# A change to a kernel

A Trainium2 kernel in Tile. Each change is traced through the code before it is run; then its result is given, and at the end why.

## The inputs

From the reference program:

~~~python
D_MODEL = 1024
BATCH = 1
SEQ = 1024
DEPTH = 1
CTX_LEN = 256
GRID_W = 64
N_MIXERS = 3
ALPHA = (2 * DEPTH) ** 0.25
BETA = (8 * DEPTH) ** -0.25
LN_EPS = 1e-6
RMS_EPS = 1e-6
N_MOD = 6
FFN_HIDDEN = -(-8 * D_MODEL // (3 * 256)) * 256
POOL_WINDOWS = (2, 4, 8, 16)
N_POOL_GROUPS = len(POOL_WINDOWS)
POOL_GROUP_DIM = D_MODEL // N_POOL_GROUPS
HGRN_HEAD_DIM = 128
HGRN_HEADS = D_MODEL // HGRN_HEAD_DIM
HGRN_CHUNK = 64
NA_HEAD_DIM = 64
NA_HEADS = D_MODEL // NA_HEAD_DIM
NA_ROWS = 8
NA_COLS = 16
NA_QBLOCK = 16
NA_KBAND = 32
N_POOL_LAYERS = len(range(0, DEPTH, N_MIXERS))
N_HGRN_LAYERS = len(range(1, DEPTH, N_MIXERS))
N_NA_LAYERS = len(range(2, DEPTH, N_MIXERS))
DEPTH_2 = 2
EPS = 1e-6
DA_HEADS = 8
DA_QK_DIM = 64
DA_V_DIM = 2 * DA_QK_DIM
DA_WIDTH = DA_HEADS * DA_V_DIM
Q_BLOCK = 128
ML_HEADS = 4
ML_QK_DIM = 128
ML_V_DIM = 256
ML_WIDTH = ML_HEADS * ML_V_DIM
ML_CHUNK = 128
CONV_WIDTH = 4
SG_GROUPS = 8
SG_CHUNK = 128
SG_WIDTH = 2 * D_MODEL
def setup_inputs(seed=0):
    out = dict(first_inputs(seed))
    for name, value in second_inputs(seed + 1).items():
        if name != "x":
            out[name + "_2"] = value
    return out
def setup_inputs(seed=0):
    import zlib
    import numpy as np
    out = dict(_drawn_inputs(seed))
    spreads = {}
    factors = {'pool_scale': 8.0,
     'l0_b_igate_2': 64.0,
     'l0_conv_b_2': 4.337,
     'l0_lambda_k2_2': 7.049,
     'l1_sg_norm_g_2': 3.525}
    for name, (base, spread) in spreads.items():
        noise = np.random.default_rng([zlib.crc32(name.encode()), seed]).standard_normal(out[name].shape)
        drawn = base * np.exp(spread * noise) if base else spread * noise
        out[name] = __import__('jax').numpy.asarray(drawn.astype(out[name].dtype))
    for name, factor in factors.items():
        out[name] = (out[name] * factor).astype(out[name].dtype)
    return out
~~~

## The kernel

This version passes the check below. Parts that the changes do not touch are left out, as marked.

~~~python
import math
from contextlib import ExitStack
import numpy as np
import concourse.bacc as bacc
import concourse.bass as bass
import concourse.tile as tile
from concourse import mybir
from concourse.bass_utils import run_bass_kernel_spmd
F32 = mybir.dt.float32
F32R = mybir.dt.float32r
BF16 = mybir.dt.bfloat16
AF = mybir.ActivationFunctionType
# ... lines 13 to 16 left out
P = 128
S = 1024
D = 1024
KD = D // P
NT = S // P
F = 2816
NF = F // P
ALPHA = 2.0 ** 0.25
EPS = 1e-6
WINDOWS = (2, 4, 8, 16)
PAD = 8
LAM_INIT = 0.8 - 0.6 * math.exp(-0.3 * 0)
# ... lines 29 to 41 stand in the diff
        cnt = np.clip(t + hi + 1, 0, S) - np.clip(t - lo, 0, S)
        a[:, C_FAC + g * NT:C_FAC + (g + 1) * NT] = (w / cnt).reshape(NT, P).T
# ... lines 44 to 53 stand in the diff
    dbg = dbg or {}
    const = es.enter_context(tc.tile_pool(name="const", bufs=1))
    dram = es.enter_context(tc.tile_pool(name="dram", bufs=1, space=DRAM))
    htp = es.enter_context(tc.tile_pool(name="htp", bufs=1))
    wp = es.enter_context(tc.tile_pool(name="wp", bufs=2))
    ps = es.enter_context(tc.tile_pool(name="ps", bufs=2, space=PSUM))
    def dtile(name, shape):
        if name in dbg:
            return dbg[name]
        return dram.tile(shape, F32, name=name, tag=name)
    x2_d = dtile("x2_d", [S, D])
    h1_d = dtile("h1_d", [S, D])
    y0_d = dtile("y0_d", [2048, S])
# ... lines 67 to 83 stand in the diff
        def __init__(self, name):
            self.hi = [htp.tile([P, KD, 512], F32R, name=f"{name}_hi{h}", tag=f"hi{h}") for h in range(2)]
            self.lo = [htp.tile([P, KD, 512], F32R, name=f"{name}_lo{h}", tag=f"lo{h}") for h in range(2)]
    def load_w(srcs, scale=None):
        hi = wp.tile([P, KD, 256], F32R, name="whi", tag="whi")
        lo = wp.tile([P, KD, 256], F32R, name="wlo", tag="wlo")
        for kk in range(2):
            raw = wp.tile([P, 4, 256], F32, name="wraw", tag="wraw", bufs=3)
            c0 = 0
            for s in srcs:
                c = s.shape[1]
                nc.sync.dma_start(
                    out=raw[:, :, c0:c0 + c],
                    in_=s[kk * 512:(kk + 1) * 512, :].rearrange("(k p) c -> p k c", p=P))
                c0 += c
            ksl = slice(kk * 4, kk * 4 + 4)
            nc.scalar.activation(out=hi[:, ksl, :], in_=raw, func=AF.Copy)
            nc.vector.tensor_tensor(out=lo[:, ksl, :], in0=raw, in1=hi[:, ksl, :].bitcast(F32), op=ALU.subtract)
        return hi, lo
    def load_wo(src, j, scale=None, row=None):
        hi = wp.tile([P, 2, D], F32R, name="wohi", tag="whi")
        lo = wp.tile([P, 2, D], F32R, name="wolo", tag="wlo")
        for b in range(2):
            raw = wp.tile([P, D], F32, name="wraw", tag="wraw", bufs=3)
            nc.sync.dma_start(out=raw, in_=src[(2 * j + b) * P:(2 * j + b + 1) * P, :])
            if row is not None:
                nc.gpsimd.tensor_tensor(out=raw, in0=raw, in1=row, op=ALU.mult)
            if scale is None:
                nc.scalar.activation(out=hi[:, b, :], in_=raw, func=AF.Copy)
                nc.vector.tensor_tensor(out=lo[:, b, :], in0=raw, in1=hi[:, b, :].bitcast(F32), op=ALU.subtract)
            else:
                sc = scale(2 * j + b)
                nc.scalar.activation(out=hi[:, b, :], in_=raw, func=AF.Identity, scale=sc)
                nc.vector.scalar_tensor_tensor(out=lo[:, b, :], in0=raw, scalar=sc, in1=hi[:, b, :].bitcast(F32),
                                               op0=ALU.mult, op1=ALU.subtract)
        return hi, lo
    def t_unit(o, w, c0, ht, half, c=P):
        whi, wlo = w
# ... lines 122 to 126 left out
    def n_unit(o, w, ht, t):
        whi, wlo = w
        h, ts = t // 4, slice((t % 4) * P, (t % 4 + 1) * P)
# ... lines 130 to 136 left out
            o = ps.tile([P, 2, 256], F32, name="mm", tag="mm")
# ... lines 138 to 140 left out
    def split_into(ht, t, src, tmp, pool_lo):
        h, ts = t // 4, slice((t % 4) * P, (t % 4 + 1) * P)
        for d in range(2):
            tp = ps.tile([P, 4, P], F32, name="tp", tag="x")
            for k in range(4):
                nc.tensor.transpose(tp[:, k, :], src[:, (4 * d + k) * P:(4 * d + k + 1) * P], ident)
            ksl = slice(4 * d, 4 * d + 4)
            hi, lo = ht.hi[h][:, ksl, ts], ht.lo[h][:, ksl, ts]
            if d in pool_lo:
                f = tmp[:, d * 512:(d + 1) * 512].rearrange("p (k t) -> p k t", k=4)
                nc.scalar.activation(out=f, in_=tp, func=AF.Copy)
                nc.scalar.activation(out=hi, in_=f, func=AF.Copy)
                nc.gpsimd.tensor_tensor(out=lo, in0=f, in1=hi.bitcast(F32), op=ALU.subtract)
            else:
                nc.scalar.activation(out=hi, in_=tp, func=AF.Copy)
# ... lines 156 to 171 stand in the diff
    put_rows(R_CB, v1(A["l0_conv_b_2"]))
# ... lines 173 to 199 stand in the diff
            nmod[0] += 1
            for kk in range(2):
                nc.sync.dma_start(out=m[:, 4 * kk:4 * kk + 4, :],
                                  in_=mw[kk * 512:(kk + 1) * 512, ch * D + j * 512:ch * D + (j + 1) * 512]
                                  .rearrange("(k p) c -> p k c", p=P))
            return m
        def mod_cols(ch, bias, name):
            o = ps.tile([P, KD], F32, name="mc", tag="mm")
            for j in range(2):
                m = mod_piece(ch, j)
                for b in range(4):
                    for k in range(KD):
                        nc.tensor.matmul(o[:, 4 * j + b:4 * j + b + 1], lhsT=m[:, k, b * P:(b + 1) * P],
                                         rhs=s_c[:, k:k + 1], start=(k == 0), stop=(k == KD - 1))
# ... lines 214 to 243 stand in the diff
                step *= 2
                cur = win
            ws = cur[:, PAD - lo:PAD - lo + S]
            ed = st.tile([P, 16], F32, name="ed", bufs=2)
            cc = C_CNT + g * 16
            nc.vector.tensor_tensor(out=ed[:, :8], in0=xT[:, PAD:PAD + 8], in1=cst[:, cc:cc + 8], op=ALU.mult)
            nc.vector.tensor_tensor(out=ed[:, 8:], in0=xT[:, PAD + S - 8:PAD + S], in1=cst[:, cc + 8:cc + 16],
                                    op=ALU.mult)
            body = xT[:, PAD:PAD + S]
            nc.vector.scalar_tensor_tensor(out=body, in0=body, scalar=-float(w), in1=ws, op0=ALU.mult, op1=ALU.add)
            nc.vector.tensor_tensor(out=body[:, :8], in0=ed[:, :8], in1=ws[:, :8], op=ALU.add)
            nc.vector.tensor_tensor(out=body[:, S - 8:], in0=ed[:, 8:], in1=ws[:, S - 8:], op=ALU.add)
        pw = wp.tile([P, KD, 256], F32, name="pw", tag="wlo")
        nc.sync.dma_start(out=pw, in_=A["pool_w"][0].rearrange("g (k p) d -> p (g k) d", p=P))
        for g, w in enumerate(WINDOWS):
            nc.vector.tensor_scalar(out=r4[:, 0, g * 256:(g + 1) * 256], in0=r4[:, 0, g * 256:(g + 1) * 256],
                                    scalar1=1.0 / w, scalar2=None, op0=ALU.mult)
        for b in range(KD):
# ... lines 262 to 288 stand in the diff
                nc.vector.bn_stats(out=bs[:, i, :], in_=x[:, i * 512:(i + 1) * 512])
# ... lines 290 to 305 stand in the diff
                    gs = slice(g * 256, (g + 1) * 256)
                    yf = st.tile([P, 256], F32, name="yf", bufs=2)
                    nc.scalar.activation(out=yf, in_=y[:, gs], func=AF.Identity,
                                         scale=cst[:, C_FAC + g * NT + t:C_FAC + g * NT + t + 1])
                    nc.vector.scalar_tensor_tensor(out=a[:, gs], in0=a[:, gs], scalar=ALPHA, in1=yf,
                                                   op0=ALU.mult, op1=ALU.add)
            else:
                nc.vector.scalar_tensor_tensor(out=a, in0=a, scalar=ALPHA, in1=y, op0=ALU.mult, op1=ALU.add)
            mv = const.tile([P, 2], F32, name="mv", bufs=2)
# ... lines 315 to 320 stand in the diff
                for k in range(4):
                    nc.tensor.transpose(tp[:, k, :], a[:, (4 * d + k) * P:(4 * d + k + 1) * P], ident)
# ... lines 323 to 351 stand in the diff
                    t_unit(og, wg, b * P, ht, half)
                    sg = ff.tile([P, 512], F32, name="sg", bufs=2)
                    nc.scalar.activation(out=sg, in_=og, func=AF.Silu)
                    ou = ps.tile([P, 512], F32, name="mm", tag="mm")
                    t_unit(ou, wu, b * P, ht, half)
                    nc.vector.tensor_tensor(out=sg, in0=sg, in1=ou, op=ALU.mult)
                    nc.scalar.activation(out=ph[:, hs], in_=sg, func=AF.Copy)
# ... lines 359 to 384 stand in the diff
                        nc.tensor.matmul(o[:, ds_], lhsT=ph[:, ts], rhs=wlo[:, b, ds_], start=False, stop=False)
                    for d in range(2):
                        ds_ = slice(d * 512, (d + 1) * 512)
# ... lines 388 to 394 stand in the diff
                nmr = const.tile([P, 1], F32, name="nmr", bufs=2)
                nc.vector.scalar_tensor_tensor(out=nmr, in0=mv[:, 0:1], scalar=-1.0, in1=mv[:, 1:2],
                                               op0=ALU.mult, op1=ALU.mult)
# ... lines 398 to 408 stand in the diff
                A["l0_post_g_2"], x2_d, A["l1_pre_g_2"], h1_d, (hh := HT("ho")))
    ht = hh
    odd_mixer(tc, locals())
    out_product(tc, locals(), "o1", y1_d, A["l1_w_out_2"], None, A["l1_post_g_2"], h1_d, None, out, None)
    es.close()
def pre_norm(nc, const, junk, rsqrt, hn, split_into, ht, t, a, grow, tmp, pool_lo):
    ss = const.tile([P, 1], F32, name="ss", bufs=2)
    nc.scalar.activation(out=junk, in_=a, func=AF.Square, accum_out=ss)
    nc.vector.tensor_scalar(out=ss, in0=ss, scalar1=1.0 / D, scalar2=EPS, op0=ALU.mult, op1=ALU.add)
    rsqrt(ss, ss)
    nc.vector.scalar_tensor_tensor(out=hn, in0=a, scalar=ss, in1=grow, op0=ALU.mult, op1=ALU.mult)
    split_into(ht, t, hn, tmp, pool_lo)
def even_mixer(tc, L):
    nc = tc.nc
    A, ht, ps, const, dram, cols, ident, identb, maskb, upper = (
        L[n] for n in ("A", "ht", "ps", "const", "dram", "cols", "ident", "identb", "maskb", "upper"))
    load_w, t_unit, n_product, rsqrt, bcast, junk, wp = (
        L[n] for n in ("load_w", "t_unit", "n_product", "rsqrt", "bcast", "junk", "wp"))
# ... lines 427 to 439 stand in the diff
        nc.sync.dma_start(out=gb[0:4, :], in_=A["l0_b_igate_2"].rearrange("(h o) -> h o", o=1))
        nc.sync.dma_start(out=gb[4:8, :], in_=A["l0_b_fgate_2"].rearrange("(h o) -> h o", o=1))
        gtmp = ev.tile([P, 2048], F32, name="gtmp", tag="og")
        gts = gtmp[0:8, 0:S]
        for half in range(2):
            o = ps.tile([P, 512], F32, name="mm", tag="mm")
            t_unit(o[0:8, :], (gwh, gwl), 0, ht, half, c=8)
            nc.vector.tensor_scalar(out=gts[:, half * 512:(half + 1) * 512], in0=o[0:8, :], scalar1=gb,
                                    scalar2=None, op0=ALU.add)
        nc.gpsimd.dma_start(out=gt_d, in_=gts)
        R = 32
# ... lines 451 to 460 left out
        tp = ps.tile([P, R], F32, name="tp", tag="x")
# ... lines 462 to 504 left out
        mc = const.tile([R, 2], F32, name="mc2")
# ... lines 506 to 516 left out
        tp = ps.tile([P, 3, R], F32, name="tp", tag="x")
# ... lines 518 to 538 left out
            o = ps.tile([P, 512], F32, name="mm", tag="mm")
# ... lines 540 to 559 left out
        for pair in range(4):
            vn = ev.tile([P, NT, 257], F32, name="vn", tag="vn")
            zs = ev.tile([P, NT, 256], F32, name="zs", tag="zs")
            for hh in range(2):
# ... lines 564 to 572 left out
                if hh == 0:
                    wz = load_w([w_in[:, E_Z + pair * 256:E_Z + (pair + 1) * 256]])
                    def ev_z(pr, o):
                        th = ev.tile([P, 2, 256], F32, name="th", tag="th", bufs=2)
# ... lines 577 to 581 left out
                yn = ev.tile([P, NT, P], F32, name="yn", tag="yn", bufs=1)
                for ib in range(2):
                    ob = ps.tile([P, 4, P], F32, name="ob", tag="x")
                    for ii in range(4):
# ... lines 586 to 612 left out
                        for j0 in range(0, i + 1, 4):
                            j1 = min(j0 + 4, i + 1)
                            tp = ps.tile([P, 4, P], F32, name="tp", tag="x")
# ... lines 616 to 623 left out
                    for ii in range(4):
                        nc.scalar.activation(out=junk[:, 0:P], in_=ob[:, ii, :], func=AF.Square, accum_out=ss[:, ii:ii + 1])
                    nc.vector.reciprocal(out=ri, in_=s0[:, 0, 4 * ib:4 * ib + 4])
                    nc.vector.tensor_tensor(out=ss, in0=ss, in1=ri, op=ALU.mult)
                    nc.vector.tensor_tensor(out=ss, in0=ss, in1=ri, op=ALU.mult)
                    nc.vector.tensor_scalar(out=ss, in0=ss, scalar1=1.0 / P, scalar2=EPS, op0=ALU.mult, op1=ALU.add)
                    rsqrt(fa, ss)
                    nc.vector.tensor_tensor(out=fa, in0=fa, in1=ri, op=ALU.mult)
                    for ii in range(4):
                        t = 4 * ib + ii
                        nc.vector.scalar_tensor_tensor(out=yn[:, t, :], in0=ob[:, ii, :], scalar=fa[:, ii:ii + 1],
                                                       in1=zs[:, t, hh * P:(hh + 1) * P], op0=ALU.mult, op1=ALU.mult)
                    tp = ps.tile([P, 4, P], F32, name="tp", tag="x")
                    for ii in range(4):
# ... lines 638 to 644 stand in the diff
            for i in range(2):
                blk = i * 4 + h
                xp = ev.tile([P, S + 4], F32, name="xp", tag=f"f{i}")
                nc.vector.memset(xp[:, 0:3], 0.0)
                for half in range(2):
                    o = ps.tile([P, 512], F32, name="mm", tag="mm")
                    t_unit(o, wqk, i * P, ht, half)
                    nc.scalar.activation(out=xp[:, 3 + half * 512:3 + (half + 1) * 512], in_=o, func=AF.Copy)
                cv = ev.tile([P, S], F32, name="cv", tag=f"f{2 + i}")
                cw = lambda j: cols[:, R_CW + j * 8 + blk:R_CW + j * 8 + blk + 1]
                nc.vector.tensor_scalar(out=cv, in0=xp[:, 0:S], scalar1=cw(0), scalar2=cols[:, R_CB + blk:R_CB + blk + 1],
                                        op0=ALU.mult, op1=ALU.add)
                for j in range(1, 4):
                    nc.vector.scalar_tensor_tensor(out=cv, in0=xp[:, j:j + S], scalar=cw(j), in1=cv,
                                                   op0=ALU.mult, op1=ALU.add)
                th = ev.tile([P, S], F32, name="cth", tag=f"pe{i}", bufs=2)
# ... lines 661 to 674 left out
            nc.gpsimd.affine_select(out=dm, in_=dm, pattern=[[0, NT], [1, P]], base=0, channel_multiplier=-1,
                                    compare_op=ALU.is_ge, fill=0.0)
# ... lines 677 to 684 left out
            wo = load_w([w_in[:, E_MO + h * 256:E_MO + (h + 1) * 256]])
# ... lines 686 to 690 left out
            def ev_z(pr, o):
                th = ev.tile([P, 2, 256], F32, name="th", tag="th", bufs=2)
# ... lines 693 to 706 left out
            for c in range(NT):
# ... lines 708 to 713 left out
                if c < NT - 1:
                    tp = ps.tile([P, P], F32, name="tp", tag="x")
# ... lines 716 to 735 left out
            nc.vector.tensor_scalar(out=ss, in0=ss, scalar1=0.25 / 256, scalar2=EPS, op0=ALU.mult, op1=ALU.add)
            rsqrt(fa, ss)
            nc.vector.scalar_tensor_tensor(out=fa, in0=fa, scalar=0.5, in1=rc, op0=ALU.mult, op1=ALU.mult)
            for c in range(NT):
                nc.vector.scalar_tensor_tensor(out=og[:, c, :], in0=og[:, c, :], scalar=fa[:, c:c + 1],
                                               in1=zs[:, c, :], op0=ALU.mult, op1=ALU.mult)
            for e in range(2):
                for g4 in range(2):
                    tp = ps.tile([P, 4, P], F32, name="tp", tag="x")
                    for i in range(4):
                        nc.tensor.transpose(tp[:, i, :], og[:, 4 * g4 + i, e * P:(e + 1) * P], ident)
# ... lines 747 to 753 stand in the diff
    load_w, t_unit, n_product, rsqrt, bcast, junk, wp = (
        L[n] for n in ("load_w", "t_unit", "n_product", "rsqrt", "bcast", "junk", "wp"))
    y1_d = L["y1_d"]
    w_in = A["l1_w_in_2"]
    with tc.tile_pool(name="od", bufs=1, reuse_waits="tile") as od:
        vn = [od.tile([P, NT, 256], F32, name=f"v{b}", tag=f"v{b}") for b in range(8)]
        sv = const.tile([P, NT, 8], F32, name="sv")
        for b in range(8):
            w = load_w([w_in[:, 2048 + b * 256:2048 + (b + 1) * 256]])
            def ev_v(pr, o):
                dst = vn[b][:, 2 * pr:2 * pr + 2, :]
                nc.scalar.activation(out=dst, in_=o, func=AF.Gelu_apprx_tanh)
# ... lines 766 to 771 left out
        for g4 in range(2):
            tp = ps.tile([P, 4, P], F32, name="tp", tag="x")
# ... lines 774 to 787 left out
        for e2 in range(8):
            wu = load_w([w_in[:, e2 * 256:(e2 + 1) * 256]])
            wz = load_w([w_in[:, 4096 + e2 * 256:4096 + (e2 + 1) * 256]])
            for b in range(2):
                e = 2 * e2 + b
                for half in range(2):
                    o = ps.tile([P, 512], F32, name="mm", tag="mm")
# ... lines 795 to 797 left out
                    o = ps.tile([P, 512], F32, name="mm", tag="mm")
                    t_unit(o, wz, b * P, ht, half)
                    th = od.tile([P, 512], F32, name="th", bufs=2)
                    nc.scalar.activation(out=th, in_=o, func=AF.Tanh, scale=0.5)
                    nc.vector.scalar_tensor_tensor(out=th, in0=th, scalar=1.0, in1=o, op0=ALU.add, op1=ALU.mult)
                    nc.vector.scalar_tensor_tensor(out=u, in0=u, scalar=0.5, in1=th, op0=ALU.mult, op1=ALU.mult)
                    o = ps.tile([P, 4, P], F32, name="vs", tag="x")
                    for i in range(4):
                        nc.tensor.matmul(o[:, i, :], lhsT=vn[e2][:, 4 * half + i, b * P:(b + 1) * P], rhs=ws[:, e2, :],
                                         start=True, stop=True)
                    y = od.tile([P, 512], F32, name="y", bufs=2)
                    nc.vector.scalar_tensor_tensor(out=y.rearrange("p (c t) -> p c t", c=4), in0=o,
                                                   scalar=cols[:, R_SG + e:R_SG + e + 1],
# ... lines 811 to 832 stand in the diff
                raw = op.tile([P, S], F32, name="yr", tag="yr", bufs=2)
                r0 = (2 * j + b) * P
                nc.sync.dma_start(out=raw, in_=y_d[r0:r0 + P, :])
                yh = op.tile([P, S], F32R, name="yh", tag="yh", bufs=4)
                yl = op.tile([P, S], F32R, name="yl", tag="yl", bufs=4)
# ... lines 838 to 849 stand in the diff
                        nc.tensor.matmul(o[:, ds_], lhsT=yh[:, ts], rhs=wlo[:, b, ds_], start=False, stop=False)
                    for d in range(2):
# ... lines 852 to 862 stand in the diff
                ss = const.tile([P, 1], F32, name="ss", bufs=2)
                nc.scalar.activation(out=junk, in_=a, func=AF.Square, accum_out=ss)
                nc.vector.tensor_scalar(out=ss, in0=ss, scalar1=1.0 / D, scalar2=EPS, op0=ALU.mult, op1=ALU.add)
# ... lines 866 to 874 stand in the diff
        "l0_ml_head_g_2", "l0_w_out_2", "l0_post_g_2", "l1_pre_g_2", "l1_w_in_2", "l1_sg_norm_g_2",
        "l1_w_spatial_2", "l1_b_spatial_2", "l1_w_out_2", "l1_post_g_2"]
def kernel(**inputs):
    nc = bacc.Bacc("TRN2", target_bir_lowering=False, num_devices=1)
    arrays, aps = {}, {}
    for name in _INS:
        a = np.ascontiguousarray(inputs[name])
        arrays[f"in_{name}"] = a
        aps[name] = nc.dram_tensor(f"in_{name}", a.shape, mybir.dt.from_np(a.dtype), kind="ExternalInput").ap()
    cst = shape_constants()
    arrays["in_cst"] = cst
    aps["cst"] = nc.dram_tensor("in_cst", cst.shape, F32, kind="ExternalInput").ap()
    out = nc.dram_tensor("out", (1, S, D), F32, kind="ExternalOutput").ap()
# ... lines 888 to 891 left out
~~~

## The check

Each version is built for the chip and then run in the instruction-level simulator with its race detector on. The run must end, and the outputs must be finite and agree with the reference within bounds. A version can fail by a data race, a semaphore race, a deadlock, NaN or inf, wrong values, a read of memory that it has not written, or a refusal by the build. The simulator fills memory that was never written with NaN and refuses most reads of bytes that still belong to an earlier tile. Tile gives a tile its slot at its first write; tiles of one tag take their slots in the order in which the code first writes them, while other ready work may be reordered; a deadlock over slots is found when the kernel is built.

## Change 1, to the kernel above

~~~diff
--- before.py
+++ after.py
@@ -29,13 +29,12 @@
 ML_SCALE = 4.0 * math.sqrt(128.0)
 E_Q, E_K, E_V, E_Z = 0, 1024, 2048, 3072
 E_MQ, E_MK, E_MV, E_G, E_MO, E_MZ = 4096, 4608, 5120, 6144, 6152, 7176
-C_ID, C_U, C_MASK, C_FAC, C_CNT, NCONST = 0, 128, 256, 384, 448, 512
+C_ID, C_U, C_FAC, C_CNT, NCONST = 0, 128, 256, 288, 352
 def shape_constants():
     a = np.zeros((P, NCONST), np.float32)
     i = np.arange(P)
     a[:, C_ID:C_ID + P] = np.eye(P)
     a[:, C_U:C_U + P] = i[:, None] <= i[None, :]
-    a[:, C_MASK:C_MASK + P] = np.where(i[None, :] <= i[:, None], 0.0, -1e30)
     t = np.arange(S)
     for g, w in enumerate(WINDOWS):
         lo, hi = w // 2, w - 1 - w // 2
@@ -44,10 +43,14 @@
         a[:, C_CNT + g * 16:C_CNT + g * 16 + 8] = -cnt[None, :8]
         a[:, C_CNT + g * 16 + 8:C_CNT + g * 16 + 16] = -cnt[None, -8:]
     return a
-R_C, R_SC1, R_SH2, R_SC2, R_LG, R_LB, R_CW, R_CB, R_DG, R_MG, R_SG, NROWS = (
-    0, 8, 16, 24, 32, 40, 48, 80, 88, 89, 91, 107)
-class Ctx:
-    pass
+R_C, R_SC1, R_G1, R_SH2, R_SC2, R_G2, R_LG, R_LB, R_CW, R_CB, R_DG, R_MG, R_SG, NROWS = (
+    0, 8, 16, 24, 32, 40, 48, 56, 64, 96, 104, 105, 107, 123)
+def visit(j, n):
+    if j < n - 2:
+        return [(j, t) for t in range(NT)]
+    if j < n - 1:
+        return []
+    return [(g, t) for half in range(2) for g in (n - 2, n - 1) for t in range(4 * half, 4 * half + 4)]
 def build(tc, A, out, dbg=None):
     nc = tc.nc
     es = ExitStack()
@@ -67,17 +70,30 @@
     y1_d = dtile("y1_d", [2048, S])
     gt_d = dtile("gt_d", [8, S])
     mx_d = dtile("mx_d", [32, P])
+    accp = es.enter_context(ExitStack())
+    accp_ = accp.enter_context(tc.tile_pool(name="accp", bufs=1, side="right"))
+    acc = [accp_.tile([P, D], F32, name=f"acc{t}", tag=f"acc{t}") for t in range(NT)]
+    g2row = accp_.tile([P, D], F32, name="g2row")
+    rows = const.tile([P, P], F32, name="rows", tag="dg", bufs=2)
+    nc.vector.memset(rows, 0.0)
+    nc.gpsimd.dma_start(out=rows[R_C:R_C + 8, :], in_=A["c"].rearrange("o (k p) -> (o k) p", p=P))
     cst = const.tile([P, NCONST], F32, name="cst")
-    nc.sync.dma_start(out=cst, in_=A["cst"])
+    nc.scalar.dma_start(out=cst, in_=A["cst"])
+    for t in range(NT):
+        nc.sync.dma_start(out=acc[t], in_=A["x"][0, t * P:(t + 1) * P, :])
     ident = cst[:, C_ID:C_ID + P]
     upper = cst[:, C_U:C_U + P]
     identb = const.tile([P, P], BF16, name="identb")
     maskb = const.tile([P, P], BF16, name="maskb")
     nc.vector.tensor_copy(identb, ident)
-    nc.vector.tensor_copy(maskb, cst[:, C_MASK:C_MASK + P])
+    nc.gpsimd.memset(maskb, 0.0)
+    nc.gpsimd.affine_select(out=maskb, in_=maskb, pattern=[[-1, P]], base=0, channel_multiplier=1,
+                            compare_op=ALU.is_ge, fill=-1e30)
     mhalf = const.tile([P, 8], F32, name="mhalf")
     nc.vector.memset(mhalf, -0.5)
     junk = const.tile([P, S], BF16, name="junk")
+    ones = const.tile([P, P], F32, name="ones")
+    nc.vector.memset(ones, 1.0)
     def rsqrt(o, v):
         nc.gpsimd.tensor_tensor(out=o, in0=v, in1=mhalf[:v.shape[0], :v.shape[1]], op=ALU.pow)
     class HT:
@@ -156,16 +172,12 @@
                 nc.vector.tensor_tensor(out=lo, in0=tp, in1=hi.bitcast(F32), op=ALU.subtract)
     def bcast(dst, src):
         nc.sync.dma_start(out=dst, in_=src.partition_broadcast(P))
-    rows = const.tile([P, P], F32, name="rows")
-    nc.vector.memset(rows, 0.0)
     mw, mb = A["mod_w"][0], A["mod_b"]
     def put_rows(r, src):
-        nc.sync.dma_start(out=rows[r:r + src.shape[0], :], in_=src)
+        nc.gpsimd.dma_start(out=rows[r:r + src.shape[0], :], in_=src)
     v8 = lambda ap: ap.rearrange("o (k p) -> (o k) p", p=P)
     v1 = lambda ap: ap.rearrange("(k p) -> k p", p=P)
-    put_rows(R_C, v8(A["c"]))
-    put_rows(R_SC1, v8(mb[:, D:2 * D]))
-    put_rows(R_SH2, v8(mb[:, 3 * D:5 * D]))
+    put_rows(R_SC1, v8(mb[:, D:6 * D]))
     put_rows(R_LG, v8(A["ln_g"][0, 0:1, :]))
     put_rows(R_LB, v8(A["ln_b"][0, 0:1, :]))
     put_rows(R_CW, v8(A["l0_conv_w_2"]))
@@ -173,27 +185,21 @@
     put_rows(R_DG, v1(A["l0_da_head_g_2"]))
     put_rows(R_MG, v1(A["l0_ml_head_g_2"]))
     put_rows(R_SG, v1(A["l1_sg_norm_g_2"]))
+    tp = ps.tile([P, 8], F32, name="tp", tag="x")
+    nc.tensor.transpose(tp, rows[0:8, :], ident[0:8, 0:8])
+    s_c = const.tile([P, KD], F32, name="s_c")
+    nc.scalar.activation(out=s_c, in_=tp, func=AF.Silu)
     cols = const.tile([P, P], F32, name="cols")
     tp = ps.tile([P, P], F32, name="tp", tag="x")
     nc.tensor.transpose(tp, rows, ident)
     nc.vector.tensor_copy(cols, tp)
-    s_c = const.tile([P, KD], F32, name="s_c")
-    nc.scalar.activation(out=s_c, in_=cols[:, R_C:R_C + 8], func=AF.Silu)
     wog = const.tile([P, 3], F32, name="wog")
     nc.vector.tensor_scalar(out=wog[:, 0:1], in0=cols[:, R_DG:R_DG + 1], scalar1=0.5 * (1.0 - LAM_INIT),
                             scalar2=None, op0=ALU.mult)
     nc.vector.tensor_scalar(out=wog[:, 1:3], in0=cols[:, R_MG:R_MG + 2], scalar1=0.5, scalar2=None, op0=ALU.mult)
-    accp = tc.tile_pool(name="accp", bufs=1)
-    accp_ = accp.__enter__()
-    acc = [accp_.tile([P, D], F32, name=f"acc{t}", tag=f"acc{t}") for t in range(NT)]
-    g2row = accp_.tile([P, D], F32, name="g2row")
     with tc.tile_pool(name="st", bufs=1) as st:
-        xs = acc
-        for t in range(NT):
-            nc.sync.dma_start(out=xs[t], in_=A["x"][0, t * P:(t + 1) * P, :])
         r4 = wp.tile([P, 2, D], F32, name="r4", tag="whi")
         nc.scalar.dma_start(out=r4[:, 0, :], in_=A["pool_scale"][0:1, :].partition_broadcast(P))
-        nc.scalar.dma_start(out=r4[:, 1, :], in_=mb[0:1, 2 * D:3 * D].partition_broadcast(P))
         nmod = [0]
         def mod_piece(ch, j):
             m = htp.tile([P, KD, 512], F32, name="mw", tag=("hi0", "lo0", "hi1", "lo1")[nmod[0] % 4])
@@ -214,30 +220,39 @@
             r = const.tile([P, KD], F32, name=name)
             nc.vector.tensor_tensor(out=r, in0=o, in1=bias, op=ALU.add)
             return r
+        def row_of(col, dst):
+            for j in range(2):
+                o = ps.tile([P, 4, P], F32, name="mr", tag="mm")
+                for b in range(4):
+                    dg = const.tile([P, P], F32, name="dg", tag="dg", bufs=2)
+                    nc.vector.tensor_scalar(out=dg, in0=ident, scalar1=col[:, 4 * j + b:4 * j + b + 1], scalar2=None,
+                                            op0=ALU.mult)
+                    nc.tensor.matmul(o[:, b, :], lhsT=ones, rhs=dg, start=True, stop=True)
+                nc.vector.tensor_copy(dst(j), o.rearrange("p b c -> p (b c)"))
         sc1 = mod_cols(1, cols[:, R_SC1:R_SC1 + 8], "sc1")
         sc1p = const.tile([P, KD], F32, name="sc1p")
         nc.vector.tensor_scalar(out=sc1p, in0=sc1, scalar1=1.0, scalar2=None, op0=ALU.add)
-        pT = []
-        for b in range(KD):
-            xT = st.tile([P, S + 2 * PAD], F32, name=f"xT{b}", tag=f"xT{b}")
-            nc.gpsimd.memset(xT[:, 0:PAD], 0.0)
-            nc.gpsimd.memset(xT[:, PAD + S:], 0.0)
-            pT.append(xT)
-        for h in range(2):
-            for b in (7, 6, 5, 4, 3, 2, 1, 0):
-                tp = ps.tile([P, 4, P], F32, name="tp", tag="x")
-                for i in range(4):
-                    nc.tensor.transpose(tp[:, i, :], xs[4 * h + i][:, b * P:(b + 1) * P], ident)
-                nc.scalar.activation(out=pT[b][:, PAD + h * 512:PAD + (h + 1) * 512], in_=tp, func=AF.Copy)
+        pT = st.tile([P, KD, S + 2 * PAD], F32, name="pT")
+        nc.gpsimd.memset(pT[:, :, 0:PAD], 0.0)
+        nc.gpsimd.memset(pT[:, :, PAD + S:], 0.0)
+        for t in range(NT):
+            tp = ps.tile([P, KD, P], F32, name="tp8", tag="s")
+            for b in range(KD):
+                nc.tensor.transpose(tp[:, b, :], acc[t][:, b * P:(b + 1) * P], ident)
+            for i in range(2):
+                nc.scalar.activation(out=pT[:, 4 * i:4 * i + 4, PAD + t * P:PAD + (t + 1) * P],
+                                     in_=tp[:, 4 * i:4 * i + 4, :], func=AF.Copy)
         for b in (7, 6, 5, 4, 3, 2, 1, 0):
             g = b // 2
             w = WINDOWS[g]
             lo = w // 2
-            eng = nc.gpsimd if b in (7, 5, 3) else nc.vector
-            xT = pT[b]
+            pool = b in (7, 5)
+            eng = nc.gpsimd if pool else nc.vector
+            xT = pT[:, b, :]
             cur, n = xT, S + 2 * PAD
             step = 1
-            win = wp.tile([P, S + 2 * PAD], F32, name="win", tag="wraw", bufs=3)
+            win = (wp if pool else st).tile([P, S + 2 * PAD], F32, name="win", tag="wraw" if pool else "win",
+                                            bufs=3 if pool else 1)
             while step < w:
                 eng.tensor_tensor(out=win[:, :n - step], in0=cur[:, :n - step], in1=cur[:, step:n], op=ALU.add)
                 n -= step
@@ -262,27 +277,12 @@
             g = b // 2
             nc.vector.scalar_tensor_tensor(out=pw[:, b, :], in0=pw[:, b, :], scalar=sc1p[:, b:b + 1],
                                            in1=r4[:, 0, g * 256:(g + 1) * 256], op0=ALU.mult, op1=ALU.mult)
-        for j in range(2):
-            m = mod_piece(2, j)
-            o = ps.tile([P, 512], F32, name="mr", tag="mm")
-            for k in range(KD):
-                nc.tensor.matmul(o, lhsT=s_c[:, k:k + 1].to_broadcast([P, P]), rhs=m[:, k, :],
-                                 start=(k == 0), stop=(k == KD - 1))
-            g1 = r4[:, 1, j * 512:(j + 1) * 512]
-            nc.vector.tensor_tensor(out=g1, in0=o, in1=g1, op=ALU.add)
-            for b in range(4 * j, 4 * j + 4):
-                g = b // 2
-                nc.vector.tensor_tensor(out=pw[:, b, :], in0=pw[:, b, :], in1=r4[:, 1, g * 256:(g + 1) * 256],
-                                        op=ALU.mult)
-        sc2 = mod_cols(4, cols[:, R_SC2:R_SC2 + 8], "sc2")
-        sh2 = mod_cols(3, cols[:, R_SH2:R_SH2 + 8], "sh2")
-        ht = HT("h")
-        hG = const.tile([P, KD], F32, name="hG")
-        hB = const.tile([P, KD], F32, name="hB")
-        nc.vector.tensor_scalar(out=sc2, in0=sc2, scalar1=1.0, scalar2=None, op0=ALU.add)
-        nc.vector.tensor_tensor(out=hG, in0=sc2, in1=cols[:, R_LG:R_LG + 8], op=ALU.mult)
-        nc.vector.tensor_tensor(out=hB, in0=sc2, in1=cols[:, R_LB:R_LB + 8], op=ALU.mult)
-        nc.vector.tensor_tensor(out=hB, in0=hB, in1=sh2, op=ALU.add)
+        g1 = mod_cols(2, cols[:, R_G1:R_G1 + 8], "g1")
+        row_of(g1, lambda j: r4[:, 1, j * 512:(j + 1) * 512])
+        for b in range(KD):
+            g = b // 2
+            nc.vector.tensor_tensor(out=pw[:, b, :], in0=pw[:, b, :], in1=r4[:, 1, g * 256:(g + 1) * 256],
+                                    op=ALU.mult)
         def ln_stats(x, mv):
             bs = const.tile([P, 2, 6], F32, name="bs", bufs=2)
             for i in range(2):
@@ -290,16 +290,12 @@
             nc.vector.bn_aggr(out=mv, in_=bs)
             nc.vector.tensor_scalar(out=mv[:, 1:2], in0=mv[:, 1:2], scalar1=EPS, scalar2=None, op0=ALU.add)
             rsqrt(mv[:, 1:2], mv[:, 1:2])
-        arow = st.tile([P, 2, D], F32, name="arow")
-        bcast(arow[:, 0, :], A["ln_g"][0, 0:1, :])
-        bcast(arow[:, 1, :], A["ln_b"][0, 0:1, :])
-        nc.scalar.mul(arow, arow, ALPHA)
         for t in range(NT):
             a = acc[t]
             y = ps.tile([P, D], F32, name="yp", tag="s")
             for g in range(4):
                 for k in range(2):
-                    nc.tensor.matmul(y[:, g * 256:(g + 1) * 256], lhsT=pT[2 * g + k][:, PAD + t * P:PAD + (t + 1) * P],
+                    nc.tensor.matmul(y[:, g * 256:(g + 1) * 256], lhsT=pT[:, 2 * g + k, PAD + t * P:PAD + (t + 1) * P],
                                      rhs=pw[:, 2 * g + k, :], start=(k == 0), stop=(k == 1))
             if t in (0, NT - 1):
                 for g in range(4):
@@ -315,6 +311,18 @@
             ln_stats(a, mv)
             nc.vector.tensor_scalar(out=a, in0=a, scalar1=mv[:, 0:1], scalar2=mv[:, 1:2],
                                     op0=ALU.subtract, op1=ALU.mult)
+        sc2 = mod_cols(4, cols[:, R_SC2:R_SC2 + 8], "sc2")
+        sh2 = mod_cols(3, cols[:, R_SH2:R_SH2 + 8], "sh2")
+        ht = HT("h")
+        hG = const.tile([P, KD], F32, name="hG")
+        hB = const.tile([P, KD], F32, name="hB")
+        nc.vector.tensor_scalar(out=sc2, in0=sc2, scalar1=1.0, scalar2=None, op0=ALU.add)
+        nc.vector.tensor_tensor(out=hG, in0=sc2, in1=cols[:, R_LG:R_LG + 8], op=ALU.mult)
+        nc.vector.tensor_tensor(out=hB, in0=sc2, in1=cols[:, R_LB:R_LB + 8], op=ALU.mult)
+        nc.vector.tensor_tensor(out=hB, in0=hB, in1=sh2, op=ALU.add)
+        first = [load_w([A["ffn_w_in"][0][:, 0:256]])]
+        for t in range(NT):
+            a = acc[t]
             h, ts = t // 4, slice((t % 4) * P, (t % 4 + 1) * P)
             for d in range(2):
                 tp = ps.tile([P, 4, P], F32, name="tp", tag="x")
@@ -323,29 +331,41 @@
                 hf = st.tile([P, 4, P], F32, name="hf", bufs=2)
                 for k in range(4):
                     kk = 4 * d + k
-                    nc.scalar.activation(out=hf[:, k, :], in_=tp[:, k, :], func=AF.Identity,
-                                         scale=hG[:, kk:kk + 1], bias=hB[:, kk:kk + 1])
+                    if k % 2:
+                        nc.scalar.activation(out=hf[:, k, :], in_=tp[:, k, :], func=AF.Identity,
+                                             scale=hG[:, kk:kk + 1], bias=hB[:, kk:kk + 1])
+                    else:
+                        nc.vector.tensor_scalar(out=hf[:, k, :], in0=tp[:, k, :], scalar1=hG[:, kk:kk + 1],
+                                                scalar2=hB[:, kk:kk + 1], op0=ALU.mult, op1=ALU.add)
                 ksl = slice(4 * d, 4 * d + 4)
-                nc.vector.tensor_copy(ht.hi[h][:, ksl, ts], hf)
+                nc.scalar.activation(out=ht.hi[h][:, ksl, ts], in_=hf, func=AF.Copy)
                 nc.vector.tensor_tensor(out=ht.lo[h][:, ksl, ts], in0=hf, in1=ht.hi[h][:, ksl, ts].bitcast(F32),
                                         op=ALU.subtract)
+        arow = st.tile([P, 2, D], F32, name="arow")
+        bcast(arow[:, 0, :], A["ln_g"][0, 0:1, :])
+        bcast(arow[:, 1, :], A["ln_b"][0, 0:1, :])
+        nc.scalar.mul(arow, arow, ALPHA)
+        for a in acc:
             nc.gpsimd.tensor_tensor(out=a, in0=a, in1=arow[:, 0, :], op=ALU.mult)
             nc.gpsimd.tensor_tensor(out=a, in0=a, in1=arow[:, 1, :], op=ALU.add)
     with tc.tile_pool(name="ff", bufs=1, reuse_waits="tile") as ff:
         w_in, w_out = A["ffn_w_in"][0], A["ffn_w_out"][0]
+        for tag in ("ph", "pl"):
+            ff.tile([P, S], F32R, name="first_" + tag, tag=tag, bufs=4)
         nrow = [ff.tile([P, D], F32, name=f"nrow{i}", tag=f"nrow{i}") for i in range(3)]
         bcast(nrow[0], A["ln_g"][0, 1:2, :])
         bcast(nrow[1], A["ln_b"][0, 1:2, :])
         bcast(nrow[2], A["l0_pre_g_2"].rearrange("(o d) -> o d", o=1))
         NG = NF // 2
         hn_t = HT("hn")
+        parts = []
         for j in range(NG):
-            wg = load_w([w_in[:, j * 256:(j + 1) * 256]])
+            wg = first[0] if j == 0 else load_w([w_in[:, j * 256:(j + 1) * 256]])
             wu = load_w([w_in[:, F + j * 256:F + (j + 1) * 256]])
             prod = []
             for b in range(2):
-                ph = ff.tile([P, S], F32R, name="ph", tag="ph", bufs=3)
-                pl = ff.tile([P, S], F32R, name="pl", tag="pl", bufs=3)
+                ph = ff.tile([P, S], F32R, name="ph", tag="ph", bufs=4)
+                pl = ff.tile([P, S], F32R, name="pl", tag="pl", bufs=4)
                 for half in range(2):
                     hs = slice(half * 512, (half + 1) * 512)
                     og = ps.tile([P, 512], F32, name="mm", tag="mm")
@@ -359,26 +379,29 @@
                     nc.vector.tensor_tensor(out=pl[:, hs], in0=sg, in1=ph[:, hs].bitcast(F32), op=ALU.subtract)
                 prod.append((ph, pl))
             if j == 0:
-                r4 = ff.tile([P, D], F32, name="r4g", tag="hn")
-                bcast(r4, mb[0:1, 5 * D:6 * D])
+                o = ps.tile([P, KD], F32, name="mc", tag="x")
                 for i in range(4):
-                    m0 = wp.tile([P, 4, 256], F32, name="mw0", tag="wraw", bufs=3)
-                    m1 = wp.tile([P, 4, 256], F32, name="mw1", tag="wraw", bufs=3)
-                    o = ps.tile([P, 256], F32, name="mr", tag="mm")
-                    for kk, m in enumerate((m0, m1)):
+                    ms = []
+                    for kk in range(2):
+                        m = wp.tile([P, 4, 256], F32, name="mw2", tag="wraw", bufs=3)
                         nc.sync.dma_start(out=m, in_=mw[kk * 512:(kk + 1) * 512, 5 * D + i * 256:5 * D + (i + 1) * 256]
                                           .rearrange("(k p) c -> p k c", p=P))
-                        for k in range(4):
-                            nc.tensor.matmul(o, lhsT=s_c[:, 4 * kk + k:4 * kk + k + 1].to_broadcast([P, P]), rhs=m[:, k, :],
-                                             start=(kk + k == 0), stop=(kk * 4 + k == 7))
-                    nc.vector.tensor_tensor(out=g2row[:, i * 256:(i + 1) * 256], in0=o,
-                                            in1=r4[:, i * 256:(i + 1) * 256], op=ALU.add)
+                        ms.append(m)
+                    for b in range(2):
+                        for k in range(KD):
+                            nc.tensor.matmul(o[:, 2 * i + b:2 * i + b + 1], lhsT=ms[k // 4][:, k % 4, b * P:(b + 1) * P],
+                                             rhs=s_c[:, k:k + 1], start=(k == 0), stop=(k == KD - 1))
+                g2 = const.tile([P, KD], F32, name="g2")
+                nc.vector.tensor_tensor(out=g2, in0=o, in1=cols[:, R_G2:R_G2 + 8], op=ALU.add)
+                row_of(g2, lambda j: g2row[:, j * 512:(j + 1) * 512])
             whi, wlo = load_wo(w_out, j, row=g2row)
-            for t in range(NT):
+            parts.append((prod, whi, wlo))
+            for jj, t in visit(j, NG):
+                prod_, whi, wlo = parts[jj]
                 o = ps.tile([P, D], F32, name="op", tag="s")
                 ts = slice(t * P, (t + 1) * P)
                 for b in range(2):
-                    ph, pl = prod[b]
+                    ph, pl = prod_[b]
                     for d in range(2):
                         ds_ = slice(d * 512, (d + 1) * 512)
                         nc.tensor.matmul(o[:, ds_], lhsT=ph[:, ts], rhs=whi[:, b, ds_], start=(b == 0), stop=False)
@@ -388,7 +411,7 @@
                         nc.tensor.matmul(o[:, ds_], lhsT=pl[:, ts], rhs=whi[:, b, ds_], start=False, stop=(b == 1))
                 a = acc[t]
                 nc.vector.tensor_tensor(out=a, in0=a, in1=o, op=ALU.add)
-                if j < NG - 1:
+                if jj < NG - 1:
                     continue
                 mv = const.tile([P, 2], F32, name="mv", bufs=2)
                 ln_stats(a, mv)
@@ -398,11 +421,11 @@
                 nc.scalar.activation(out=a, in_=a, func=AF.Identity, scale=mv[:, 1:2], bias=nmr)
                 nc.vector.tensor_tensor(out=a, in0=a, in1=nrow[0], op=ALU.mult)
                 nc.gpsimd.tensor_tensor(out=a, in0=a, in1=nrow[1], op=ALU.add)
-                nc.gpsimd.dma_start(out=x2_d[t * P:(t + 1) * P, :], in_=a)
+                nc.sync.dma_start(out=x2_d[t * P:(t + 1) * P, :], in_=a)
                 hn = ff.tile([P, D], F32, name="hn", tag="hn", bufs=1)
-                pre_norm(nc, const, junk, rsqrt, hn, split_into, hn_t, t, a, nrow[2], a, (0, 1))
+                pre_norm(nc, const, junk, rsqrt, hn, split_into, hn_t, t, a, nrow[2], a, ())
         ht = hn_t
-    accp.__exit__(None, None, None)
+    accp.close()
     even_mixer(tc, locals())
     out_product(tc, locals(), "o0", y0_d, A["l0_w_out_2"],
                 lambda blk: wog[:, 0:1] if blk < 8 else wog[:, 1 + blk % 2:2 + blk % 2],
@@ -427,13 +450,13 @@
     y0_d, gt_d, mx_d = L["y0_d"], L["gt_d"], L["mx_d"]
     w_in = A["l0_w_in_2"]
     with tc.tile_pool(name="ev", bufs=1, reuse_waits="tile") as ev:
-        for tag, n, w_ in (("f0", 1, S + 4), ("f1", 1, S + 4), ("f4", 1, S), ("pe0", 2, S), ("pe1", 2, S), ("yn", 1, S),
-                           ("th", 2, 512)):
+        for tag, n, w_ in (("f0", 1, S + 4), ("f1", 1, S + 4), ("f4", 1, S), ("f2", 1, S), ("f3", 1, S), ("f5", 1, S),
+                           ("pe0", 2, S), ("pe1", 2, S), ("yn", 1, S), ("th", 2, 512)):
             ev.tile([P, w_], F32, name="first_" + tag, tag=tag, bufs=n)
-        gw = ev.tile([P, KD, 8], F32, name="gw")
+        gw = const.tile([P, KD, 8], F32, name="gw")
         nc.sync.dma_start(out=gw, in_=w_in[:, E_G:E_G + 8].rearrange("(k p) c -> p k c", p=P))
-        gwh = ev.tile([P, KD, 8], F32R, name="gwh")
-        gwl = ev.tile([P, KD, 8], F32R, name="gwl")
+        gwh = const.tile([P, KD, 8], F32R, name="gwh")
+        gwl = const.tile([P, KD, 8], F32R, name="gwl")
         nc.vector.tensor_copy(gwh, gw)
         nc.vector.tensor_tensor(out=gwl, in0=gw, in1=gwh.bitcast(F32), op=ALU.subtract)
         gb = const.tile([8, 1], F32, name="gb")
@@ -638,7 +661,7 @@
                         nc.tensor.transpose(tp[:, ii, :], yn[:, 4 * ib + ii, :], ident)
                     yt = ev.tile([P, 512], F32, name="yt", tag="yt", bufs=2)
                     nc.scalar.activation(out=yt, in_=tp, func=AF.Copy)
-                    nc.gpsimd.dma_start(out=y0_d[h * P:(h + 1) * P, ib * 512:(ib + 1) * 512], in_=yt)
+                    nc.scalar.dma_start(out=y0_d[h * P:(h + 1) * P, ib * 512:(ib + 1) * 512], in_=yt)
         for h in range(4):
             wqk = load_w([w_in[:, E_MQ + h * P:E_MQ + (h + 1) * P], w_in[:, E_MK + h * P:E_MK + (h + 1) * P]])
             qk = []
@@ -747,7 +770,7 @@
                     yt = ev.tile([P, 512], F32, name="yt", tag="yt", bufs=2)
                     nc.scalar.activation(out=yt, in_=tp, func=AF.Copy)
                     r0 = 1024 + h * 256 + e * P
-                    nc.gpsimd.dma_start(out=y0_d[r0:r0 + P, g4 * 512:(g4 + 1) * 512], in_=yt)
+                    nc.scalar.dma_start(out=y0_d[r0:r0 + P, g4 * 512:(g4 + 1) * 512], in_=yt)
 def odd_mixer(tc, L):
     nc = tc.nc
     A, ht, ps, const, cols, ident, upper = (L[n] for n in ("A", "ht", "ps", "const", "cols", "ident", "upper"))
@@ -811,22 +834,25 @@
                                                    in1=bb[:, e2:e2 + 1, :].to_broadcast([P, 4, P]),
                                                    op0=ALU.mult, op1=ALU.add)
                     nc.vector.tensor_tensor(out=y, in0=y, in1=u, op=ALU.mult)
-                    nc.gpsimd.dma_start(out=y1_d[e * P:(e + 1) * P, half * 512:(half + 1) * 512], in_=y)
+                    nc.sync.dma_start(out=y1_d[e * P:(e + 1) * P, half * 512:(half + 1) * 512], in_=y)
 def out_product(tc, L, name, y_d, w_out, wscale, post_g, res_d, pre_g, dst, ht):
     nc = tc.nc
     ps, const, load_wo, rsqrt, bcast, junk, split_into = (
         L[n] for n in ("ps", "const", "load_wo", "rsqrt", "bcast", "junk", "split_into"))
     row = lambda v: v.rearrange("(o d) -> o d", o=1)
     with tc.tile_pool(name=name, bufs=1, reuse_waits="tile") as op:
-        for tag, n in (("yr", 2), ("yh", 4), ("yl", 4)):
-            op.tile([P, S], F32, name="first_" + tag, tag=tag, bufs=n)
+        op.tile([P, S], F32, name="first_yr", tag="yr", bufs=2)
+        pg = op.tile([P, D], F32, name="pg")
+        if pre_g is not None:
+            ng = op.tile([P, D], F32, name="ng")
+        for tag in ("yh", "yl"):
+            op.tile([P, S], F32R, name="first_" + tag, tag=tag, bufs=4)
         acc = [op.tile([P, D], F32, name=f"{name}a{t}", tag=f"a{t}") for t in range(NT)]
-        pg = op.tile([P, D], F32, name="pg")
         bcast(pg, row(post_g))
         if pre_g is not None:
-            ng = op.tile([P, D], F32, name="ng")
             bcast(ng, row(pre_g))
         NG = 8
+        parts = []
         for j in range(NG):
             yb = []
             for b in range(2):
@@ -838,12 +864,13 @@
                 nc.scalar.activation(out=yh, in_=raw, func=AF.Copy)
                 nc.vector.tensor_tensor(out=yl, in0=raw, in1=yh.bitcast(F32), op=ALU.subtract)
                 yb.append((yh, yl))
-            whi, wlo = load_wo(w_out, j, scale=wscale)
-            for t in range(NT):
+            parts.append((yb, *load_wo(w_out, j, scale=wscale)))
+            for jj, t in visit(j, NG):
+                yb_, whi, wlo = parts[jj]
                 ts = slice(t * P, (t + 1) * P)
                 o = ps.tile([P, D], F32, name="op", tag="s")
                 for b in range(2):
-                    yh, yl = yb[b]
+                    yh, yl = yb_[b]
                     for d in range(2):
                         ds_ = slice(d * 512, (d + 1) * 512)
                         nc.tensor.matmul(o[:, ds_], lhsT=yh[:, ts], rhs=whi[:, b, ds_], start=(b == 0), stop=False)
@@ -852,11 +879,11 @@
                         ds_ = slice(d * 512, (d + 1) * 512)
                         nc.tensor.matmul(o[:, ds_], lhsT=yl[:, ts], rhs=whi[:, b, ds_], start=False, stop=(b == 1))
                 a = acc[t]
-                if j == 0:
+                if jj == 0:
                     nc.scalar.activation(out=a, in_=o, func=AF.Copy)
                 else:
                     nc.vector.tensor_tensor(out=a, in0=a, in1=o, op=ALU.add)
-                if j < NG - 1:
+                if jj < NG - 1:
                     continue
                 res = op.tile([P, D], F32, name="res", tag="res", bufs=2)
                 nc.sync.dma_start(out=res, in_=res_d[ts, :])
@@ -866,9 +893,9 @@
                 rsqrt(ss, ss)
                 nc.vector.scalar_tensor_tensor(out=a, in0=a, scalar=ss, in1=pg, op0=ALU.mult, op1=ALU.mult)
                 (nc.vector if t == NT - 1 else nc.gpsimd).tensor_tensor(out=a, in0=a, in1=res, op=ALU.add)
-                nc.gpsimd.dma_start(out=dst[ts, :], in_=a)
+                nc.sync.dma_start(out=dst[ts, :], in_=a)
                 if ht is not None:
-                    pre_norm(nc, const, junk, rsqrt, res, split_into, ht, t, a, ng, a, (1,))
+                    pre_norm(nc, const, junk, rsqrt, res, split_into, ht, t, a, ng, a, ())
 _INS = ["x", "c", "mod_w", "mod_b", "ln_g", "ln_b", "ffn_w_in", "ffn_w_out", "pool_w", "pool_scale",
         "l0_pre_g_2", "l0_w_in_2", "l0_b_igate_2", "l0_b_fgate_2", "l0_conv_w_2", "l0_conv_b_2",
         "l0_lambda_q1_2", "l0_lambda_k1_2", "l0_lambda_q2_2", "l0_lambda_k2_2", "l0_da_head_g_2",
~~~

### Trace

1. Hunks in order.
 - Constants: `C_MASK` dropped, `NCONST` becomes 352, and the row table gains `R_G1` and `R_G2`. `visit` is added.
 - Head of `build`: `accp` moves to `side="right"`, `rows` takes const tag `dg` (bufs 2), x loads go on sync, the mask is built with `affine_select`, and `ones` is added.
 - Rows: one `put_rows` covers D:6D, and `s_c` comes from a transpose of 8 rows.
 - Mixer 0: `row_of` is added, `pT` becomes one tile, transposes go through PSUM tag `s`, `win` is split over `wp` and `st`, and `g1` uses `mod_cols`.
 - Norm: a separate pass over t, with `first` preloaded.
 - FFN: `ph`/`pl` get 4 slots, `g2` is built as columns, and the product loop follows `visit` with `parts`.
 - Even mixer: `gw` tiles move to const and the reservation list grows. Some DMAs change queue.
 - `out_product`: allocation order changes, and the same `visit` is used.

2. Constants. `C_FAC` = 256 holds 4*8 = 32 columns, ending at 288 = `C_CNT`. That holds 4*16 = 64, ending at 352 = `NCONST`. Rows: 40 rows from `mb[:, D:6 * D]` land at 8..47, so chunk 1 is at 8, 2 at 16, 3 at 24, 4 at 32 and 5 at 40, matching SC1, G1, SH2, SC2, G2. LG is 48, LB 56, CW 64..95, CB 96, DG 104, MG 105..106, SG 107..122. These agree.

3. Mask. `pattern=[[-1, P]]`, `channel_multiplier=1`, `is_ge` keeps 0 where p - i >= 0 and fills -1e30 elsewhere. The removed `np.where(i[None, :] <= i[:, None], 0.0, -1e30)` gave the same values. The source is written by `nc.gpsimd.memset(maskb, 0.0)`.

4. `s_c`. `rows[0:8, :]` against `ident[0:8, 0:8]` gives [128, 8], the shape of `tp`. Rows 0..7 come from the `c` DMA after the memset; Tile orders the two. Does sharing tag `dg` starve `rows`? Its last printed reader is `nc.tensor.transpose(tp, rows, ident)`, before any `dg` tile. The first `dg` takes the other slot, and the second takes this one once that transpose is done. No stall.

5. `row_of`. A matrix of ones times a diagonal of `col` puts `col[q]` in every row at column q, which is the broadcast row. Each of the four groups writes 128 separate columns of one bank with `start` and `stop` in the same matmul, so clearing the bank's bits harms nothing: the Trainium skill's page on PSUM says such a clear removes bits and leaves data.

6. `pT`. `tp8` is 8*128*4 = 4096 B, the size of the other tag `s` tiles. b = 0..3 fall in the first bank and 4..7 in the second. Each activation reads one bank. `memset` covers both pads and the eight copies cover 8..1031. `win` for b = 7 and 5 uses `wraw`, and for the rest the single `st` slot, each released before the next first write. Sound.

7. Modulation pieces run hi0, lo0 (chunk 1), hi1, lo1 (chunk 2), hi0, lo0 (chunk 4), hi1, lo1 (chunk 3). `HT("h")` is first written after all of them. `first` takes the second `whi` and `wlo` slots beside `r4` and `pw`. Both of these end with the mixer, so `wu` of j = 0 can follow.

8. Space, FFN phase: htp 65536, wp 32768 + 3*4160 = 45248, accp 36864, and ff 16384*2 + 12288 + 4096 + 4096 = 53248. The sum is 200896 B plus const. `out_product` sums to 65536 + 45248 + 90112 = 200896 as well, the same pool size before the change. Const grows by about 1.2 KiB (ones 512, dg 512, gw 768, g1 and g2 64, cst -640), and its total is partly in lines left out. The printed const tiles come to roughly 7.8 KiB of about 12096 B, so no refusal is shown.

9. Does `visit` fit the slots of `wp`? In the FFN, NG = 22 // 2 = 11. Trips j = 0..8 return all eight tiles at once. The `whi` tag has two slots: `wp = es.enter_context(tc.tile_pool(name="wp", bufs=2))`, and neither `load_w` nor `load_wo` overrides it (`tag="whi"` in both). Each trip writes three tiles in the order wg, wu, wo.
 - First trip: wg_0 (`first`) and wu_0 hold both slots. wo_0 takes wg_0's slot after its last `t_unit`. wg_1 takes wu_0's slot. wu_1 takes wo_0's slot after the eight products of trip 0. It flows.
 - Middle trip j = 5: the same, since wo_5's readers stand in the code before wu_6.

10. Trip j = 9: `j < n - 2` is 9 < 9, false; `j < n - 1` is 9 < 10, true, so `return []`. wo_9 is loaded by `whi, wlo = load_wo(w_out, j, row=g2row)` and kept in `parts` with no reader in this trip. Trip j = 10: wg_10 takes the slot freed by wu_9. Now wo_9 and wg_10 fill `whi`, and likewise `wlo`. wu_10 needs a slot.

11. Can wg_10 leave first? Its last reader is the `og` product of b = 1, half = 1. The PSUM tag `mm` is first written in code order: og(b0,h0), ou(b0,h0), og(b0,h1), and so on. ou(b0,h0) is written by `t_unit(ou, wu, b * P, ht, half)` and needs wu_10. So og(b0,h1) and everything later in tag `mm` waits for wu_10, which waits for wg_10. That way out is shut.

12. Can wo_9 leave first? Its readers are (9, 0..3) and (9, 4..7) from `for half in range(2) for g in (n - 2, n - 1)`. Tag `s` tiles are first written in code order, so (9, 4) comes after (10, 0..3). Those read wo_10 and the trip's `ph`/`pl`. wo_10 is first written in `whi` after wu_10, and `ph` of trip 10 needs `ou`, hence wu_10. The cycle is wu_10 -> wo_9 released -> (9,4..7) -> (10,0..3) -> wo_10 and ph_10 -> wu_10. Reordering ready work cannot help: only (9, 0..3) is ready among the products, and these do not free wo_9.

13. Raising `ph` and `pl` to four slots holds the two trips' activations (2 + 2), but the weight tags stayed at two. In `out_product`, trips 6 and 7 need just wo_6 and wo_7: two slots, with four for `yh` and `yl`. That use closes.

14. Remaining places. `g2` uses tag `x` for one tile over all four i, with `ms` two of three `wraw` slots; these drain. Even-mixer reservations only place addresses. The DMA queue moves keep their dependencies, which Tile tracks. Plain `split_into` with `()` takes the ScalarE/VectorE branch, already printed.

15. Weighing. The slot cycle at FFN trip 10 is independent of schedule and met when the kernel is built, before any value exists. The space refusal has no support from the printed sum. The forecast is a deadlock over the `whi`/`wlo` slots.

Verdict before the run: it deadlocks (chance of passing: 4 in 100).

### Result

The version deadlocked.

~~~text
DeadlockException: Deadlock detected!
Tile whi_4740 (needed by I-4744, InstActivation from kernel.py::116) is waiting for a slot of tag 'whi' (without tag= or offset=, a tile's tag is its name) of pool 'wp' (bufs=2); all of that tag's slots are held by whi_4730, wohi_4718.
Tile wraw_4981 (needed by I-4982, InstDMACopy from kernel.py::124) is waiting for a slot of tag 'wraw' (without tag= or offset=, a tile's tag is its name) of pool 'wp' (bufs=3); all of that tag's slots are held by wraw_4742, wraw_4746, wraw_4976.
If the tiles on a line above must be live at the same time, raise bufs= for their tag or give some of them another tag.
  line 915, in kernel: with tile.TileContext(nc) as tc:
~~~

## Trying a fix

Steps 10 to 12 found this cycle. In the first line `whi_4740` is wu_10; the holders `whi_4730` and `wohi_4718` are wg_10 and wo_9. In the second, `wraw_4981` is wo_10's second raw tile, stalled behind it. Loading wo_9 after trip 10's gate and up products breaks it.

~~~diff
--- before.py
+++ after.py
@@ -395,8 +395,9 @@
                 nc.vector.tensor_tensor(out=g2, in0=o, in1=cols[:, R_G2:R_G2 + 8], op=ALU.add)
                 row_of(g2, lambda j: g2row[:, j * 512:(j + 1) * 512])
-            whi, wlo = load_wo(w_out, j, row=g2row)
-            parts.append((prod, whi, wlo))
-            for jj, t in visit(j, NG):
-                prod_, whi, wlo = parts[jj]
+            parts.append(prod)
+            todo = visit(j, NG)
+            wo = {g: load_wo(w_out, g, row=g2row) for g in sorted({g for g, _ in todo})}
+            for jj, t in todo:
+                prod_, (whi, wlo) = parts[jj], wo[jj]
                 o = ps.tile([P, D], F32, name="op", tag="s")
                 ts = slice(t * P, (t + 1) * P)
~~~

Trip 9 now loads no output weights, so wg_10 and wu_10 fill the two slots and then give them to wo_9 and wo_10. The four `ph` and `pl` slots carry both trips, and the visiting order stays. No byte is added. `out_product` needs only two weight tiles at its end. What could remain is a fault the deadlock hid: a race among the moved DMAs. Chance of passing: 80 in 100.

The patched version passed the check.

The pass confirms that the slot cycle is gone and that no hidden fault showed in the check; the patched version was not run on a chip. The patch cures the fault and keeps the two interleaved trips. It gives up loading wo_9 before trip 10: both output loads now wait for slots that wg_10 and wu_10 free. `out_product` needs no such mending, since its trips 6 and 7 load only their two output weights.

## Why change 1 failed

The deciding rule is that tiles of one tag share its `bufs` slots and are first written in code order. Here `tc.tile_pool(name="wp", bufs=2)` gives `whi` and `wlo` two slots each, and a tile whose readers are postponed to the next trip keeps its slot until then.

Before the change, wo_j was read by all eight products of its own trip, so it could leave before the second weight load of the next one.

On a chip. The build stops while the instructions are being ordered, so no program exists and nothing reaches a chip.

The trace in hindsight. The forecast was right, and steps 10 to 12 decided it: wo_9 had no reader in its own trip, and the `mm` and `s` orders pinned wg_10 and wo_9.

The pool sums of step 8 recount to 200896 B in both phases, and the const growth to 1216 B. Its const total rested partly on left-out lines, and its printed const tiles recount to 7512 B before padding, about 7.3 KiB, a little under its rough 7.8 KiB; the conclusion stands. Step 11 relied on `t_unit`, whose body is left out after `whi, wlo = w`, reading the weights passed to it.

Step 13's claim about `out_product`, and step 8's about space, are borne out by the patched version, which leaves both as they were.

To carry over. When a change postpones the readers of a loaded weight to a later loop trip, count the live tiles of its tag through the trip that skips its products and the one after it. Raising `bufs` on the activations (`ph`, `pl`) does nothing for weight tags still at two.
